# A change to a kernel

A Trainium2 kernel in raw Bass. Each change is traced through the code before it is run; then its result is given, and at the end why.

## The inputs

From the reference program:

~~~python
D_MODEL = 1024
BATCH = 1
SEQ = 1024
DEPTH = 2
DEC_BATCH = 8
DEC_SEQ = 8
PAST_LEN = 8192
PAGE_SIZE = 128
MLA_HEADS = 8
QK_NOPE = 64
QK_ROPE = 32
V_HEAD = 64
Q_LORA = 384
KV_LORA = 256
D_MLA = MLA_HEADS * V_HEAD
ROPE_THETA = 10000.0
ATTN_SCALE = (QK_NOPE + QK_ROPE) ** -0.5
Q_BLOCK = 128
D_CONV = 256
CONV_W = 3
R_HEADS = 4
R_HEAD = 64
D_R = R_HEADS * R_HEAD
W_LORA = 64
A_LORA = 64
SHIFT_W = 3 * D_R + W_LORA + A_LORA
GN_EPS = 64e-5
RMS_EPS = 1e-6
N_BRANCH = 3
SPLITS = (Q_LORA, KV_LORA, QK_ROPE, D_MLA,
          D_CONV, D_CONV, D_CONV, D_CONV,
          SHIFT_W, D_R,
          N_BRANCH * D_MODEL)
PROJ_W = Q_LORA + KV_LORA + QK_ROPE + D_MLA + 4 * D_CONV + SHIFT_W + D_R + N_BRANCH * D_MODEL
kernel_name = 'hybrid_mla_shortconv_rwkv7_step'
~~~

The reference program's inputs, by name, type and shape:

~~~text
x_prompt: float32 [1, 1024, 1024]
x_sample: float32 [8, 8, 1024]
cache_mla_ckv: float32 [2, 640, 128, 256]
cache_mla_kpe: float32 [2, 640, 128, 32]
state_conv: float32 [2, 8, 2, 256]
state_rwkv_shift: float32 [2, 8, 896]
state_rwkv: float32 [2, 8, 4, 64, 64]
page_table: int32 [8, 64]
c_prompt: float32 [1, 1024]
c_sample: float32 [8, 1024]
norm_g: float32 [2, 1024]
w_ada: float32 [2, 1024, 3072]
b_ada: float32 [2, 3072]
w_in: float32 [2, 1024, 6432]
q_norm_g: float32 [2, 384]
w_q_b: float32 [2, 384, 768]
kv_norm_g: float32 [2, 256]
w_uk: float32 [2, 256, 8, 64]
w_uv: float32 [2, 256, 8, 64]
w_mla_out: float32 [2, 512, 1024]
conv_w: float32 [2, 3, 256]
w_conv_out: float32 [2, 256, 1024]
rwkv_mu: float32 [2, 896]
rwkv_w0: float32 [2, 256]
rwkv_w2: float32 [2, 64, 256]
rwkv_a0: float32 [2, 256]
rwkv_a2: float32 [2, 64, 256]
rwkv_k_k: float32 [2, 256]
rwkv_k_a: float32 [2, 256]
rwkv_r_k: float32 [2, 4, 64]
rwkv_gn_g: float32 [2, 256]
rwkv_gn_b: float32 [2, 256]
w_rwkv_out: float32 [2, 256, 1024]
w_out: float32 [2, 1024, 1024]
final_norm_g: float32 [1024]
~~~

## The kernel

This version passes the check below. Parts that the changes do not touch are left out, as marked.

~~~python
from contextlib import ExitStack
import numpy as np
import concourse.bass as bass
from concourse import mybir
F32 = mybir.dt.float32
I32 = mybir.dt.int32
ALU = mybir.AluOpType
ACT = mybir.ActivationFunctionType
AX = mybir.AxisListType
P = 128
D_MODEL, SEQ, DEPTH = 1024, 1024, 2
BATCHES, STEPS = 8, 8
# ... lines 13 to 20 left out
R_HEADS, R_HEAD = 4, 64
ATTN_SCALE = QK ** -0.5
DECAY_RATE = float(np.exp(-0.5))
SAMPLE = BATCHES * STEPS
T = SEQ + SAMPLE
# ... lines 26 to 43 left out
CHUNK = 64
RB = 128
# ... lines 46 to 54 left out
def constants():
    r = np.arange(P)
    parts = {}
    parts["ident"] = np.eye(P)
    parts["ones"] = np.ones((P, P))
    s, t = r[:, None], r[None, :]
    parts["quarters"] = (s % 32 == t[:, 0:16]).astype(float)
    parts["page_rows"] = np.where((r[:, None] == r[None, :] // ROWS) & (r[:, None] < GROUP), float(ROWS), 0.0)
    parts["row_of"] = (r[:, None] % ROWS + np.arange(DEPTH)[None, :] * POOL * ROWS).astype(float)
    parts["head_ones"] = (r[:, None] // 64 == r[None, :] // 64).astype(float)
# ... lines 65 to 68 left out
        out[:n, :n] = same & (s < t)
        out[:n, n:] = same & (s <= t)
        return out
    def starts(n, chunk):
        return np.tile((np.arange(n) % chunk != 0).astype(float), (P, 2))
    s, t = r[:, None] % CHUNK, np.arange(CHUNK)[None, :]
    parts["pair_chunk"] = np.concatenate([s < t, s <= t], axis=1).astype(float)
# ... lines 76 to 82 stand in the diff
    for m in [m for m in MERGES if m < STEPS]:
        t, s = r[:, None], r[None, :]
        parts[f"below_{m}"] = ((t // (2 * m) == s // (2 * m)) & (t % (2 * m) >= m) & (s % (2 * m) < m)).astype(float)
    s, t = r[:, None], r[None, :]
    parts["minus_pairs"] = -((s // 2 == t // 2) & (s < t)).astype(float)
    parts["causal"] = np.where(r[None, :] <= r[:, None], 0.0, -1e30)
    parts["new_keys"] = np.where(np.arange(STEPS)[None, :] <= r[:, None] % STEPS, 0.0, -1e30)
    parts["other_half"] = ((t != s) & (t % 64 == s % 64)).astype(float)
    parts["both_halves"] = (t % 64 == s % 64).astype(float)
    parts["same_of_32"] = (t % 32 == s % 32).astype(float)
    parts["of_batch"] = (r[:, None] // STEPS == np.arange(BATCHES)[None, :]).astype(float)
    pos = np.concatenate([np.arange(SEQ), np.tile(PAGES * PAGE + np.arange(STEPS), BATCHES)]).astype(np.float32)
    half = ROPE // 2
    inv = np.float32(10000.0) ** (-np.arange(half, dtype=np.float32) / np.float32(half))
    ang = (pos[None, :] * inv.astype(np.float32)[:, None]).astype(np.float32)
    rot = np.zeros((P, T), np.float32)
# ... lines 99 to 101 left out
    parts["rotary"] = rot
    where, col = {}, 0
    for name, a in parts.items():
        where[name] = (col, a.shape[1])
        col += a.shape[1]
    return where, np.concatenate([a.astype(np.float32) for a in parts.values()], axis=1)
# ... lines 108 to 111 left out
    def done(self, instruction, name):
        assert self.at[name] == self.last + 1, (name, self.last)
        self.last += 1
        instruction.then_inc(self.sem, 1)
    def wait(self, engine, name):
        engine.wait_ge(self.sem, self.at[name])
# ... lines 118 to 123 left out
    def sb(self, name, shape, dtype=F32):
        return self.enter_context(self.nc.sbuf_tensor(f"{self.name}_{name}", shape, dtype))
    def bank(self, name, shape=(P, 512)):
        return self.enter_context(self.nc.psum_tensor(f"{self.name}_{name}", list(shape), F32))
# ... lines 128 to 141 left out
    sb = lambda name, shape, dt=F32: ctx.enter_context(nc.sbuf_tensor(name, shape, dt))
    n_tab = sum(w for _, w in table_where.values())
    s.tables = sb("tables", [P, n_tab])
    s.tab = {k: s.tables[:, a:a + w] for k, (a, w) in table_where.items()}
# ... lines 146 to 175 left out
class Modulation:
# ... lines 177 to 222 left out
    def gain(self, dve, l, done, count):
# ... lines 224 to 226 left out
        dve.tensor_tensor(gain[:], gain[:], self.s.vecs[:, g:g + KD].unsqueeze(2).to_broadcast([P, KD, 1 + BATCHES]), ALU.mult).then_inc(done, 1)
def start(nc, s):
# ... lines 229 to 233 left out
    with Phase(nc, "start") as ph:
# ... lines 235 to 259 left out
        with nc.Block() as block:
# ... lines 261 to 327 left out
            def _(act):
# ... lines 329 to 331 left out
                for i in range(N_TILES):
# ... lines 333 to 340 left out
                    act.activation(s.o_rw[:, :, t0:t0 + n], turned_view[:, 2:4, 0:n], ACT.Copy).then_inc(copied[1], 1)
                act.wait_ge(squared, N_TILES)
                act.activation(ms[:], ms[:], ACT.Sqrt, scale=1.0 / D_MODEL, bias=eps[:, 0:1]).then_inc(rooted, 1)
                for (bank, b0, n), tiles in zip(segments, (4, 8, 9)):
                    act.wait_ge(spread, tiles)
                    act.activation(rstd[:, b0:b0 + n], bank[:, 0:n], ACT.Copy).then_inc(kept, 1)
# ... lines 347 to 401 left out
class WeightStream:
# ... lines 403 to 421 left out
        half = ROPE // 2
# ... lines 423 to 427 left out
        half, chunks = ROPE // 2, []
# ... lines 429 to 437 left out
    def heads(self, name, l):
# ... lines 439 to 446 left out
    def wait(self, pe, c):
        pe.wait_ge(self.landed[c % self.NW], self.landed_at[c])
    def w(self, c, k):
        return self.ring[:, c % self.NW, k, :]
class Projection:
# ... lines 452 to 469 left out
    def bank(self, n, g):
        return self.banks[(NG * n + g) % len(self.banks)]
    def empty(self, act, n, g, out, func):
        act.wait_ge(self.multiplied, NG * n + g + 1)
        act.activation(out, self.bank(n, g)[:, 0:THIRDS[g][1]], func).then_inc(self.emptied, 1)
# ... lines 475 to 678 left out
def project_rwkv(nc, s, l, raw_p, raw_s, load_next):
    N_CHUNKS = 9
    R = SHIFT_W // P
    with Phase(nc, "rwp") as ph:
# ... lines 683 to 690 left out
        with nc.Block() as block:
# ... lines 692 to 723 left out
            def _(act):
                for n in range(N_CHUNKS):
                    for g, (t0, m) in enumerate(THIRDS):
# ... lines 727 to 730 left out
                        else:
                            act.wait_ge(pr.multiplied, NG * n + g + 1)
                            act.activation(raw_p[:, n, 1 + t0:1 + SEQ], pr.bank(n, g)[:, 0:PROMPT_END], ACT.Copy)
                            act.activation(raw_s[:, n, :, 1:], pr.bank(n, g)[:, PROMPT_END:m].rearrange("p (b t) -> p b t", t=STEPS),
                                           ACT.Copy).then_inc(pr.emptied, 1)
# ... lines 736 to 745 left out
class GateFiller:
    def __init__(self, ph, s, l, banks, orders):
        self.s, self.stream, self.first, self.banks, self.orders = s, s.stream, s.stream.first["gates", l], banks, orders
# ... lines 749 to 770 left out
    def empty(self, act, steps=None, name=None):
        before = [e for e in self.ended if steps is None or e < (self.orders.index(steps), steps.at[name])]
        for j in range(self.n_emptied, len(before)):
            m = THIRDS[j % NG][1]
            act.wait_ge(self.multiplied, j + 1)
            if j >= 3:
                act.wait_ge(self.stored[j % 3], 16 * (j // 3))
            act.activation(self.stage[j % 3][:, 0:m], self.banks[j % 2][:, 0:m], ACT.Copy).then_inc(self.emptied, 1)
        self.n_emptied = max(self.n_emptied, len(before))
# ... lines 780 to 790 left out
class SampleRecurrence:
    def __init__(self, ph, s, raw, state, wa, rows, tiles):
        N = SAMPLE
# ... lines 794 to 805 left out
        act_names = ["tanh", "sig_w", "sig_a", "p", "p_inv", "p_before", "p_left", "norm", "tok0", "std"]
        self.D, self.E, self.A = (Steps(ph.sem("sample_" + n), names) for n, names in (("dve", dve_names), ("pe", pe_names), ("act", act_names)))
# ... lines 808 to 811 left out
        self.sg, self.av, self.cum, self.before, self.left, self.pm, self.pinv = (short(n) for n in ("sg", "av", "cum", "before", "left", "pm", "pinv"))
        self.kk, self.k_new, self.b, self.tmp, self.tmp2, self.y = (short(n) for n in ("kk", "k_new", "b", "rk", "std", "y1"))
        self.bh, self.kh, self.bp, self.kp, self.bonus = (short(n) for n in ("bh", "kh", "bp", "kp", "bonus1"))
        self.tk, self.tv, self.tbp = tiles["tk"][0:N], tiles["tv"][0:N], tiles["tb"]
        self.ab, self.dk = ([tiles[n][0:N, p] for p in range(2)] for n in ("ab", "dk"))
        self.inv, self.inv_t, self.below, self.dv, self.u0, self.u = (tiles[n][0:N] for n in ("inv", "inv_t", "below", "dv", "u0", "u"))
        self.sq = tiles["inv"][:].rearrange("p h n -> p (h n)")[:, 0:2 * N].rearrange("p (c n) -> p c n", c=2)
        self.w_t, self.u_f = tiles["w_t"][:, 0], tiles["w_t"][:, 1]
# ... lines 820 to 823 left out
    def tensor(self, pe, rows_in, wa_in, first_products):
        s, N, D, E, A, X, state, wa = self.s, SAMPLE, self.D, self.E, self.A, self.X, self.state, self.wa
        mixed, kr, tk, tv, tbp, ab, dk = self.mixed, self.kr, self.tk, self.tv, self.tbp, self.ab, self.dk
        inv, inv_t, below, dv, u = self.inv, self.inv_t, self.below, self.dv, self.u
        HD, merges, ident = R_HEAD, self.merges, s.tab["ident"]
        par = lambda p: slice(64 * p, 64 * p + 64)
        heads = [(p, c) for p in range(2) for c in range(2)]
# ... lines 831 to 844 left out
        A.wait(pe, "tanh")
# ... lines 846 to 851 left out
        A.wait(pe, "sig_a")
# ... lines 853 to 870 left out
        D.wait(pe, "inv_t")
        A.wait(pe, "tok0")
# ... lines 873 to 876 left out
        D.wait(pe, "tok1")
        for m in merges:
            last = m == merges[-1]
            prev_m = "" if m == merges[0] else str(merges[merges.index(m) - 1])
            D.wait(pe, f"inv{prev_m}")
# ... lines 882 to 885 left out
            D.wait(pe, f"below{m}")
# ... lines 887 to 894 left out
        D.wait(pe, "bonus")
# ... lines 896 to 898 left out
        D.wait(pe, f"inv_t{merges[-1]}")
# ... lines 900 to 902 left out
        D.wait(pe, "dv")
# ... lines 904 to 907 left out
        D.wait(pe, "w_t")
# ... lines 909 to 953 left out
    def scalar(self, act, first_norm):
        s, N, D, E, A, X = self.s, SAMPLE, self.D, self.E, self.A, self.X
        bias = lambda name, c: vec(s, name, c)
        empty = lambda name: self.gates.empty(act, E, name)
# ... lines 958 to 968 left out
        A.done(act.activation(self.pm, self.cum, ACT.Exp, scale=-DECAY_RATE), "p")
        A.done(act.activation(self.pinv, self.cum, ACT.Exp, scale=DECAY_RATE), "p_inv")
        D.wait(act, "before")
        A.done(act.activation(self.before, self.before, ACT.Exp, scale=-DECAY_RATE), "p_before")
        D.wait(act, "left")
        A.done(act.activation(self.left, self.left, ACT.Exp, scale=-DECAY_RATE), "p_left")
# ... lines 975 to 977 left out
        E.wait(act, "tok0")
# ... lines 979 to 986 left out
    def scalar_end(self, act, eps):
        D, E, A, N = self.D, self.E, self.A, SAMPLE
# ... lines 989 to 991 left out
    def then(self, dve, instruction, name):
        self.D.done(instruction, name)
        self.D.wait(dve, name)
    def vector(self, dve, rows_in, first_mix):
        s, N, L, D, E, A, X, state = self.s, SAMPLE, STEPS, self.D, self.E, self.A, self.X, self.state
        mixed, cum, sg, before, left, pm, pinv = self.mixed, self.cum, self.sg, self.before, self.left, self.pm, self.pinv
        kk, k_new, b, tmp, tmp2, kr = self.kk, self.k_new, self.b, self.tmp, self.tmp2, self.kr
        ab, dk, inv, inv_t, below, u0, u, y = self.ab, self.dk, self.inv, self.inv_t, self.below, self.u0, self.u, self.y
        HD, merges, ident = R_HEAD, self.merges, s.tab["ident"]
        heads = [(p, c) for p in range(2) for c in range(2)]
        cols_of = lambda p, c: slice((2 * c + p) * HD, (2 * c + p + 1) * HD)
        par = lambda p: slice(64 * p, 64 * p + 64)
        tt, stt, ts_ = dve.tensor_tensor, dve.scalar_tensor_tensor, dve.tensor_scalar
        then = lambda instruction, name: self.then(dve, instruction, name)
# ... lines 1006 to 1024 left out
        A.wait(dve, "sig_w")
# ... lines 1026 to 1029 left out
        A.wait(dve, "sig_a")
        then(ts_(k_new, self.av, -1.0, None, ALU.add), "am")
        then(tt(k_new, k_new, vec_cols(s, "rwkv_k_a", N), ALU.mult), "k_new1")
        then(stt(out=k_new, in0=k_new, scalar=1.0, in1=k, op0=ALU.add, op1=ALU.mult), "k_new")
        A.wait(dve, "norm")
# ... lines 1035 to 1038 left out
        A.wait(dve, "p_before")
# ... lines 1040 to 1043 left out
        A.wait(dve, "p_left")
# ... lines 1045 to 1048 left out
        E.wait(dve, "tok1")
        D.done(dve.tensor_copy(self.tbp[:], X[3][:, 0:D_R]), "tok1")
# ... lines 1051 to 1060 left out
        E.wait(dve, "inv")
        D.done(dve.tensor_copy(inv, four_heads(2)), "inv")
        E.wait(dve, "bonus")
        D.done(tt(self.bonus, two(X[1][:, 2 * N:4 * N]), v, ALU.mult), "bonus")
        for m in merges:
            E.wait(dve, f"below{m}")
            D.done(tt(below, four_heads(3), s.tab[f"below_{m}"][0:N, 0:N].unsqueeze(1).to_broadcast([N, 4, N]), ALU.mult), f"below{m}")
            E.wait(dve, f"inv_t{m}")
            D.wait(dve, "inv_t")
# ... lines 1070 to 1072 left out
        E.wait(dve, "dv")
        D.done(dve.tensor_copy(self.dv, four_heads(1)), "dv")
        E.wait(dve, "w_t")
        D.done(ts_(self.w_t, two(X[4][:, 0:2 * N]), -1.0, None, ALU.mult), "w_t")
        E.wait(dve, "u0")
# ... lines 1078 to 1085 left out
        D.wait(dve, "u0")
# ... lines 1087 to 1101 left out
        for c in range(2):
            E.wait(dve, f"new_state{c}")
            D.done(tt(state[:, c], state[:, c], X[4 + c].rearrange("p (b i) -> p b i", i=HD), ALU.add), f"new_state{c}")
        E.wait(dve, "mean")
        then(stt(out=y, in0=two(X[4][:, 0:2 * N]), scalar=-1.0 / HD, in1=y, op0=ALU.mult, op1=ALU.add), "centred")
        D.done(tt(self.sq, y, y, ALU.mult), "sq")
    def vector_end(self, dve):
        s, y, std = self.s, self.y, self.tmp2
        o_rw = s.o_rw[:, :, SEQ:T]
        self.A.wait(dve, "std")
        self.then(dve, dve.reciprocal(std, std), "inv_std")
        self.then(dve, dve.tensor_tensor(y, y, std, ALU.mult), "normed")
# ... lines 1114 to 1116 left out
        self.then(dve, dve.tensor_tensor(y, y, self.bonus, ALU.add), "plus_bonus")
# ... lines 1118 to 1121 left out
def recurrences(nc, s, l, raw, raw_s, state, state_s, wa, wa_in, rows, rows_in):
    N, L, HD, NP = RB, CHUNK, R_HEAD, SEQ // RB
    par = lambda p: slice(64 * p, 64 * p + 64)
    heads = [(p, c) for p in range(2) for c in range(2)]
    cols_of = lambda p, c: slice((2 * c + p) * HD, (2 * c + p + 1) * HD)
# ... lines 1127 to 1131 left out
    act_names = [("norm", 0), ("tanh", 0)]
    for i in range(NP):
        more, past = i + 1 < NP, i > 0
        this = lambda *names: [(n, i) for n in names]
        ahead = lambda *names: [(n, i + 1) for n in names] if more else []
        behind = lambda *names: [(n, i - 1) for n in names] if past else []
        dve_names += this("scan", "before", "left", "am", "k_new1", "k_new", "b", "kt", "rt", "bh", "kh", "bp", "kp", "rk1", "rk",
                          "ab", "dk", "inv_t_0", "inv_t", "inv")
        dve_names += this("below2", "inv_t2", "inv2", "bonus") + ahead("mix1") + this("below4", "inv_t4", "inv4") + ahead("mix2") + this("dv")
        dve_names += this("below8", "inv_t8", "inv8") + ahead("mix3") + behind("centred")
        dve_names += this("below16", "inv_t16", "inv16") + ahead("kk_raw", "kk_sq") + behind("sq") + this("below32", "inv_t32")
        dve_names += this("u_0", "u0", "decayed0", "state1") + ahead(*norming) + this("u1", "decayed1", "state2") + behind(*closing) + this("y")
# ... lines 1144 to 1150 stand in the diff
    act_names += [("std", final)]
    with Phase(nc, "rwkv") as ph:
        mixed = ph.sb("mixed", [P, 7, N])
        th = ph.sb("th", [64, N])
        sg, av, cum, before, left = (ph.sb(n, [P, 2, N]) for n in ("sg", "av", "cum", "before", "left"))
        pm, pinv = ph.sb("pm", [P, 2, N]), ph.sb("pinv", [P, 2, N])
        kk, kk2, k_new, b, norm_buf, std = (ph.sb(n, [P, 2, N]) for n in ("kk", "kk2", "k_new", "b", "norm", "std"))
        rk, ysq = kk2, b
        y = [ph.sb(f"y{i}", [P, 2, N]) for i in range(2)]
        kr = ph.sb("kr", [P, 2, 2, N])
        bh, bp = (ph.sb(n, [P, 2, N]) for n in ("bh", "bp"))
        kh, kp = pinv, left
        bonus = [ph.sb(f"bonus{i}", [P, 2, N]) for i in range(2)]
# ... lines 1164 to 1174 stand in the diff
        D, E, A = Steps(ph.sem("dve"), dve_names), Steps(ph.sem("pe"), pe_names), Steps(ph.sem("act"), act_names)
        tiles = dict(mixed=mixed, th=th, kr=kr, sg=sg, av=av, cum=cum, before=before, left=left, pm=pm, pinv=pinv, kk=kk, k_new=k_new, b=b,
                     rk=kk2, std=std, y1=y[1], bh=bh, kh=kh, bp=bp, kp=kp, bonus1=bonus[1], tk=tk, tv=tv, tb=tb, ab=ab, dk=dk,
                     inv=inv, inv_t=inv_t, below=below, dv=dv, u0=u0, u=u, w_t=w_t)
        sample = SampleRecurrence(ph, s, raw_s, state_s, wa, rows, tiles)
        gates = GateFiller(ph, s, l, [ph.bank(f"gate_bank{i}") for i in range(2)], [sample.E, E])
        sample.banks(gates, T0, T1, A0, A1, half(Q, 0), half(Q, 1))
# ... lines 1182 to 1187 left out
        in_chunks = lambda a: a.rearrange("p c (h l) -> p (c h) l", l=L)
        bias = lambda name, c: vec(s, name, c)
        ident = s.tab["ident"]
        tok = lambda ch: slice(ch * L, (ch + 1) * L)
        at = lambda i, ch: (2 * i + ch) % 3
        with nc.Block() as block:
# ... lines 1194 to 1204 left out
            def _(pe):
                fill = lambda n=None: gates.fill(pe, n)
                def kk_norm(i):
                    D.wait(pe, ("kk_sq", i))
                    E.done(pe.matmul(A0[:, 2 * N:4 * N], s.tab["head_ones"], flat(kk2[:]), start=True, stop=True), ("kk_norm", i))
                def lora(i):
                    D.wait(pe, ("mix3", i))
                    A.wait(pe, ("tanh", i))
                    if i:
                        A.wait(pe, ("sig_a", i - 1))
                    for c in range(2):
                        pe.matmul(A0[:, c * N:(c + 1) * N], wa[0:64, c * P:(c + 1) * P], th[:], start=True, stop=True)
                        mm = pe.matmul(A1[:, c * N:(c + 1) * N], wa[64:P, c * P:(c + 1) * P], mixed[64:P, 6, :], start=True, stop=True)
                    E.done(mm, ("lora", i))
                def pairs(i, j):
                    lhs = (bh, kh)[j]
                    for c in range(2):
                        for ch in range(2):
                            for p in range(2):
                                mm = pe.matmul(half(Q, p)[tok(ch), (2 * j + c) * 2 * L:(2 * j + c + 1) * 2 * L], lhs[par(p), c, tok(ch)],
                                               kr[par(p), c, :, tok(ch)], start=True, stop=True)
# ... lines 1226 to 1228 left out
                def new_state_first(i):
                    A.wait(pe, ("tok1", i))
                    D.wait(pe, ("dk", i))
                    for c in range(2):
                        for p in range(2):
                            for ch in range(2):
                                pe.matmul(half(Q, ch)[par(p), 128 + c * HD:128 + (c + 1) * HD], tp[tok(ch), cols_of(p, c)],
                                          tv[tok(ch), cols_of(p, c)], start=(c == 0), stop=False, skip_group_check=True)
                def y1_first(i):
                    for h, (p, c) in enumerate(heads):
                        for ch in range(2):
                            pe.matmul(half(Q, ch)[par(p), 256 + c * L:256 + (c + 1) * L], tv[tok(ch), cols_of(p, c)],
                                      dk[tok(ch), p, c, 1, :], start=False, stop=False, skip_group_check=True)
                def y2(i, ch):
                    for c in range(2):
                        for p in range(2):
                            mm = pe.matmul(A1[par(p), c * N + ch * L:c * N + (ch + 1) * L],
                                           state[par(p), at(i, ch), c, :], kr[par(p), c, 1, tok(ch)], start=True, stop=True)
                    return mm
                def y1(i, ch):
                    for c in range(2):
                        for p in range(2):
# ... lines 1251 to 1260 stand in the diff
                    kk_norm(0)
                    lora(0)
                sample.tensor(pe, rows_in, wa_in, first_products)
                gates.steps = E
                for i in range(NP):
                    fill(23)
                    D.wait(pe, ("bh", i))
# ... lines 1268 to 1273 left out
                    for c in range(2):
                        pe.transpose(T0[:, c * P:(c + 1) * P], kr[:, c, 0, :], ident)
                        mm = pe.transpose(T0[:, D_R + c * P:D_R + (c + 1) * P], mixed[:, 4 + c, :], ident)
                    E.done(mm, ("tok0", i))
                    D.wait(pe, ("kp", i))
                    for c in range(2):
                        pe.transpose(T1[:, c * P:(c + 1) * P], bp[:, c, :], ident)
                        mm = pe.transpose(T1[:, D_R + c * P:D_R + (c + 1) * P], kp[:, c, :], ident)
                    E.done(mm, ("tok1", i))
                    D.wait(pe, ("rk", i))
                    head_sums(i, "bonus", A1[:, 2 * N:4 * N], "head_ones", rk)
                    fill(4)
                    for m in MERGES:
                        prev_m = "inv" if m == 2 else f"inv{m // 2}"
# ... lines 1288 to 1301 stand in the diff
                            head_sums(i - 1, "mean", A1[:, 0:2 * N], "head_ones", y[(i - 1) % 2])
                        elif m == 32:
                            if i + 1 < NP:
                                D.wait(pe, ("dv", i))
                                kk_norm(i + 1)
                            if i:
# ... lines 1308 to 1318 stand in the diff
                            y1_first(i)
                        elif m == 16:
                            if i:
                                D.wait(pe, ("centred", i - 1))
                                D.wait(pe, ("state2", i - 1))
                            y2(i, 0)
                    D.wait(pe, ("inv_t32", i))
                    for h, (p, c) in enumerate(heads):
                        for ch in range(2):
                            mm = pe.matmul(half(Q, ch)[par(p), c * L:(c + 1) * L], tk[tok(ch), cols_of(p, c)], inv_t[tok(ch), h, :],
# ... lines 1329 to 1337 stand in the diff
                    D.wait(pe, ("u_0", i))
                    for ch in range(2):
                        if ch:
                            D.wait(pe, ("state1", i))
                        for c in range(2):
                            for p in range(2):
                                mm = pe.matmul(half(T, p)[tok(ch), c * HD:(c + 1) * HD], w_t[par(p), ch, c, :], state[par(p), at(i, ch), c, :],
                                               start=True, stop=True)
                        E.done(mm, (f"ws{ch}", i))
                        if ch:
                            E.done(y2(i, 1), ("y2", i))
# ... lines 1349 to 1353 left out
                        for c in range(2):
                            for p in range(2):
                                mm = pe.matmul(half(Q, ch)[par(p), 128 + c * HD:128 + (c + 1) * HD], tb[tok(ch), cols_of(p, c)], u[tok(ch), 2 * p + c, :],
# ... lines 1357 to 1359 left out
                    if i + 1 < NP:
                        A.wait(pe, ("y2", i))
# ... lines 1362 to 1364 left out
                head_sums(final, "mean", A1[:, 0:2 * N], "head_ones", y[final % 2])
                for q in range(2):
                    sample.turn_back(pe, half(T, q), q, rows_turned)
# ... lines 1368 to 1371 left out
                head_sums(final, "var", A0[:, 0:2 * N], "head_ones", ysq)
                for c in range(2):
                    mm = pe.transpose(A1[0:64, c * P:(c + 1) * P], state[:, at(NP, 0), c, :], ident)
# ... lines 1375 to 1377 left out
            def _(act):
                empty = lambda step=None: gates.empty(act, E if step else None, step)
                def norm(i):
                    if i:
                        empty(("kk_norm", i))
                    E.wait(act, ("kk_norm", i))
                    A.done(act.activation(norm_buf[:], two(A0[:, 2 * N:4 * N]), ACT.Sqrt), ("norm", i))
                def tanh(i):
                    D.wait(act, ("mix3", i))
                    A.done(act.activation(th[:], mixed[0:64, 6, :], ACT.Tanh), ("tanh", i))
                def std_(i):
# ... lines 1389 to 1394 stand in the diff
                act.wait_ge(eps_set, 1)
                sample.scalar(act, first_norm)
                sample.scalar_end(act, eps)
                for i in range(NP):
                    empty(("lora", i))
                    E.wait(act, ("lora", i))
                    for c in range(2):
                        op = act.activation(sg[:, c, :], A0[:, c * N:(c + 1) * N], ACT.Sigmoid, bias=bias("rwkv_w0", c))
                    A.done(op, ("sig_w", i))
                    for c in range(2):
                        op = act.activation(av[:, c, :], A1[:, c * N:(c + 1) * N], ACT.Sigmoid, bias=bias("rwkv_a0", c))
                    A.done(op, ("sig_a", i))
                    D.wait(act, ("before", i))
                    A.done(act.activation(before[:], before[:], ACT.Exp, scale=-DECAY_RATE), ("p_before", i))
                    A.done(act.activation(pm[:], cum[:], ACT.Exp, scale=-DECAY_RATE), ("p", i))
                    A.done(act.activation(pinv[:], cum[:], ACT.Exp, scale=DECAY_RATE), ("p_inv", i))
                    D.wait(act, ("left", i))
                    A.done(act.activation(left[:], left[:], ACT.Exp, scale=-DECAY_RATE), ("p_left", i))
                    empty(("tok0", i))
                    E.wait(act, ("tok0", i))
                    act.activation(tk[:], T0[:, 0:D_R], ACT.Copy)
                    A.done(act.activation(tv[:], T0[:, D_R:2 * D_R], ACT.Copy), ("tok0", i))
# ... lines 1417 to 1427 stand in the diff
                                          ACT.Copy, scale=-1.0), ("w_t", i))
                    empty(("y2", i))
                    E.wait(act, ("y2", i))
                    if i >= 2:
                        D.wait(act, ("gated", i - 2))
                    A.done(act.activation(y[i % 2][:], two(A1[:, 0:2 * N]), ACT.Copy), ("y2", i))
                empty(("mean", final))
                std_(final)
                empty()
            @block.vector
            def _(dve):
                tt, stt, ts_ = dve.tensor_tensor, dve.scalar_tensor_tensor, dve.tensor_scalar
                def then(instruction, name, i):
                    D.done(instruction, (name, i))
                    D.wait(dve, (name, i))
                def mix(i, n):
                    if n == 0:
                        then(tt(mixed[:], prev(i), cur(i), ALU.subtract), "mix1", i)
# ... lines 1446 to 1452 left out
                def kk_end(i):
                    A.wait(dve, ("norm", i))
                    then(ts_(norm_buf[:], norm_buf[:], 1e-12, None, ALU.max), "norm_max", i)
                    then(dve.reciprocal(norm_buf[:], norm_buf[:]), "norm_inv", i)
                    then(tt(kk[:], kk[:], norm_buf[:], ALU.mult), "kk", i)
                def centre(i):
                    y_ = y[i % 2][:]
                    E.wait(dve, ("mean", i))
                    then(stt(out=y_, in0=two(A1[:, 0:2 * N]), scalar=-1.0 / HD, in1=y_, op0=ALU.mult, op1=ALU.add), "centred", i)
                def close(i):
                    y_ = y[i % 2][:]
                    o_rw = s.o_rw[:, :, i * N:(i + 1) * N]
                    A.wait(dve, ("std", i))
                    then(dve.reciprocal(std[:], std[:]), "inv_std", i)
                    then(tt(y_, y_, std[:], ALU.mult), "normed", i)
                    for c in range(2):
                        D.done(ts_(y_[:, c, :], y_[:, c, :], vec(s, "rwkv_gn_g", c), vec(s, "rwkv_gn_b", c), ALU.mult, ALU.add), (f"affine{c}", i))
                    D.wait(dve, ("affine1", i))
                    then(tt(y_, y_, bonus[i % 2][:], ALU.add), "plus_bonus", i)
# ... lines 1472 to 1480 left out
                for i in range(NP):
                    r, k, v = mixed[:, 0:2, :], mixed[:, 2:4, :], mixed[:, 4:6, :]
                    A.wait(dve, ("sig_w", i))
                    then(dve.tensor_tensor_scan(flat(cum[:]), s.tab["carry_prompt"], flat(sg[:]), 0.0, ALU.mult, ALU.add), "scan", i)
                    D.done(tt(before[:], cum[:], sg[:], ALU.subtract), ("before", i))
                    last = in_chunks(cum[:])[:, :, L - 1:L].to_broadcast([P, 4, L])
                    D.done(tt(in_chunks(left[:]), last, in_chunks(cum[:]), ALU.subtract), ("left", i))
                    A.wait(dve, ("sig_a", i))
                    then(ts_(k_new[:], av[:], -1.0, None, ALU.add), "am", i)
# ... lines 1490 to 1492 left out
                    A.wait(dve, ("p_before", i))
# ... lines 1494 to 1496 left out
                    A.wait(dve, ("p_inv", i))
                    D.done(tt(bh[:], b[:], pinv[:], ALU.mult), ("bh", i))
                    D.done(tt(kh[:], k_new[:], pinv[:], ALU.mult), ("kh", i))
                    A.wait(dve, ("p_left", i))
# ... lines 1501 to 1503 left out
                    D.done(tt(rk[:], rk[:], vec_cols(s, "rwkv_r_k", N), ALU.mult), ("rk", i))
                    E.wait(dve, ("pairs1", i))
                    for j, dst in enumerate((ab, dk)):
                        D.done(tt(dst[:].rearrange("p a c r t -> p a c (r t)"),
                                  Q[:].rearrange("p (a x) -> p a x", a=2)[:, :, 4 * L * j:4 * L * (j + 1)].rearrange("p a (c y) -> p a c y", c=2),
                                  s.tab["pair_chunk"].unsqueeze(1).unsqueeze(1).to_broadcast([P, 2, 2, 2 * L]), ALU.mult), (("ab", "dk")[j], i))
# ... lines 1510 to 1524 stand in the diff
                            E.wait(dve, ("bonus", i))
                            D.done(tt(bonus[i % 2][:], two(A1[:, 2 * N:4 * N]), v, ALU.mult), ("bonus", i))
                            D.wait(dve, ("bonus", i))
                        if i + 1 < NP:
                            if m <= 8:
                                mix(i + 1, (2, 4, 8).index(m))
                            elif m == 16:
# ... lines 1532 to 1538 stand in the diff
                            centre(i - 1)
# ... lines 1540 to 1546 stand in the diff
                                  T[tok(ch), :].rearrange("p (a x) -> p a x", a=2)[:, :, 0:2 * HD], ALU.add), (f"u{ch}", i))
                        pl = pm[:, :, (ch + 1) * L - 1:(ch + 1) * L].to_broadcast([P, 2, HD])
                        then(tt(state[:, at(i, ch + 1)], state[:, at(i, ch)], pl, ALU.mult), f"decayed{ch}", i)
                        E.wait(dve, (f"new_state{ch}", i))
                        then(tt(state[:, at(i, ch + 1)], state[:, at(i, ch + 1)], two(half(Q, ch)[:, 128:256]), ALU.add), f"state{ch + 1}", i)
                        if ch == 0 and i + 1 < NP:
                            kk_end(i + 1)
# ... lines 1554 to 1556 left out
                    A.wait(dve, ("y2", i))
                    y_ = y[i % 2][:].rearrange("p c (h t) -> p h c t", h=2)
                    then(tt(y_, y_,
                            Q[:].rearrange("p (h x) -> p h x", h=2)[:, :, 256:256 + 2 * L].rearrange("p h (c t) -> p h c t", c=2), ALU.add), "y", i)
                centre(final)
                D.done(tt(ysq[:], y[final % 2][:], y[final % 2][:], ALU.mult), ("sq", final))
                for q in range(2):
                    sample.keep_row(dve, half(T, q), q, rows_turned, rows_kept)
# ... lines 1565 to 1567 left out
                dve.tensor_copy(row_p, A1[0:64, 0:D_R]).then_inc(rows_kept, 1)
# ... lines 1569 to 1585 left out
def prompt_attention(nc, s, l, q_lat, q_pe, pages):
    NT, NP = SEQ // P, HEADS // 2
    half = ROPE // 2
# ... lines 1589 to 1599 left out
    with Phase(nc, "attn") as ph:
# ... lines 1601 to 1609 left out
        S = [ph.bank(f"s{i}", (P, 1024)) for i in range(2)]
# ... lines 1611 to 1618 left out
        with nc.Block() as block:
# ... lines 1620 to 1713 left out
            def _(act):
# ... lines 1715 to 1743 left out
                def keep_turned(a):
                    _, qt, i = tiles[a]
                    for f, four in enumerate(blocks(a)):
# ... lines 1747 to 1749 left out
                        act.activation(probs_t[:, a // 2 % 2, i, 4 * f * P:4 * f * P + n], R[j % 2][:, 0:n], ACT.Copy).then_inc(ring_read, 1)
# ... lines 1751 to 1769 left out
            def _(dve):
                cos, sin = s.tab["rotary"][64:96, :], s.tab["rotary"][96:128, :]
                def rope(r, step):
# ... lines 1773 to 1784 left out
                    else:
                        dve.wait_ge(roped, 6 * r + 3 * i + 3)
                        dve.tensor_copy(q_pe[64:96, :, 2 * r + i, :], q[64:96, SEQ:T].rearrange("p (b t) -> p b t", t=STEPS)).then_inc(q_pe_kept, 1)
# ... lines 1788 to 1854 left out
    def wait(self, engine, a):
        engine.wait_ge(self.c_in[a % self.NS], 16 * (a // self.NS + 1))
    def wait_rotary(self, engine, a):
        engine.wait_ge(self.pe_in[self.rotary(a)], 16 if a < self.EARLY else 16 * ((a - self.EARLY) // self.NE + 1))
def decode_attention(nc, s, l, q_lat, q_pe, q_rows, q_pe_rows, run, pages):
# ... lines 1860 to 1869 left out
    with Phase(nc, "dec") as ph:
# ... lines 1871 to 1882 left out
        S = ph.bank("s_bank", (P, 4 * 512))
# ... lines 1884 to 1893 left out
        with nc.Block() as block:
# ... lines 1895 to 2010 left out
            def _(act):
                for k in range(2):
                    for i in range(4):
                        act.wait_ge(repeated, 4 * k + i + 1)
                        act.activation(q_rows[:, 4 * k + i].rearrange("p b q -> p (b q)"), S[:, 512 * i:512 * i + 512],
                                       ACT.Copy).then_inc(repeat_read, 1)
                new_dve.wait(act, "shifted")
                new_act.done(act.activation(x[:], x[:], ACT.Exp, scale=ATTN_SCALE), "exp")
                for a in range(G):
# ... lines 2020 to 2027 left out
                    if a == 0:
                        for y, bank in enumerate(new_banks):
                            act.wait_ge(new_valued, y + 1)
                            act.activation(o_all[0:NQ, 2 * y:2 * y + 2].rearrange("p b c -> p (b c)"), bank[0:NQ, :], ACT.Copy).then_inc(new_kept, 1)
                    for i in range(2):
# ... lines 2033 to 2035 left out
                        act.activation(probs_t[:, 512 * i:512 * i + 512], PT[i][:], ACT.Copy).then_inc(probs_copied, 1)
# ... lines 2037 to 2110 left out
def join_halves_and_lift(nc, s, l, run):
    top_all, total_all, o_all = run
    with Phase(nc, "lift") as ph:
        wuv = ph.sb("wuv", [P, 2, D_MLA])
        top, weight, total, inv = (ph.sb(n, [P, BATCHES]) for n in ("top", "weight", "total", "inv"))
# ... lines 2116 to 2177 left out
        sb = lambda n, shape: keep.enter_context(nc.sbuf_tensor(f"att{l}_{n}", shape, F32))
# ... lines 2179 to 2414 left out
def final_norm(nc, s):
    n_tiles = SEQ // P + 1
    with Phase(nc, "final") as ph:
# ... lines 2418 to 2428 left out
        with nc.Block() as block:
            @block.sync
            def _(sp):
                sp.dma_start(g[:], s.ins["final_norm_g"].rearrange("(o d) -> o d", o=1).to_broadcast([P, D_MODEL])).then_inc(g_in, 16)
# ... lines 2433 to 2518 left out
~~~

## The check

Each version is built for the chip and then run in the instruction-level simulator with its race detector on. The run must end, and the outputs must be finite and agree with the reference within bounds. A version can fail by a data race, a semaphore race, a deadlock, NaN or inf, wrong values, a read of memory that it has not written, or a refusal by the build. The simulator fills memory that was never written with NaN and refuses most reads of bytes that still belong to an earlier tile. The race detector takes semaphore waits and drains, with what follows from them, as order. Queue order serves between TensorE's matmuls and transposes, except in the row-tile case below; on another engine it does not order a compute instruction's write after an earlier compute instruction's read, whatever the distance. It also counts as data races, when nothing orders them, two engines on one PSUM bank and 32-partition quadrant, reads included; two matmuls from different row tiles of one tiling mode into one bank and quadrant; and two Pool instructions in which different Q7 cores both read or both write the same 16 partitions, the cores being counted from each operand's start partition. A wait on an engine's compute instruction covers its earlier compute instructions. Most reads of SBUF or PSUM bytes last written under another tensor's name are refused, padding included.

## Change 1, to the kernel above

~~~diff
--- before.py
+++ after.py
@@ -76,7 +76,6 @@
     for m in MERGES:
         parts[f"chunk_below_{m}"] = ((s // (2 * m) == t // (2 * m)) & (s % (2 * m) >= m) & (t % (2 * m) < m)).astype(float)
     parts["chunk_minus_pairs"] = -((s // 2 == t // 2) & (s < t)).astype(float)
-    parts["chunk_ident"] = (s == t).astype(float)
     parts["pair_sample"] = pair_masks(SAMPLE, STEPS)
     parts["carry_prompt"] = starts(RB, CHUNK)
     parts["carry_sample"] = starts(SAMPLE, STEPS)
@@ -1144,7 +1143,8 @@
         pe_names += this("pairs0", "pairs1", "tok0", "tok1", "bonus")
         pe_names += this("below2", "inv_t2", "below4", "dv", "inv_t4", "below8") + behind("mean") + this("inv_t8", "below16", "inv_t16", "below32")
         pe_names += ahead("kk_norm") + behind("var") + this("inv_t32", "w_t", "u_0", "ws0", "new_state0", "ws1", "y2", "y1", "new_state1") + ahead("lora")
-        act_names += this("sig_w", "sig_a", "p_before", "p", "p_inv", "p_left", "tok0", "tok1") + behind("std") + ahead("norm", "tanh") + this("w_t", "y2")
+        act_names += this("sig_w", "sig_a", "p_before", "p", "p_inv", "p_left", "tok0", "tok1", "inv_x", "inv_x2", "inv_x4", "inv_x8", "inv_x16")
+        act_names += behind("std") + ahead("norm", "tanh") + this("inv_x32", "w_t", "y2")
     final = NP - 1
     dve_names += [("centred", final), ("sq", final)] + [(n, final) for n in closing]
     pe_names += [("mean", final), ("var", final)]
@@ -1164,11 +1164,13 @@
         tk, tv, tb, tp = (ph.sb(n, [P, D_R]) for n in ("tk", "tv", "tb", "tp"))
         ab, dk = (ph.sb(n, [P, 2, 2, 2, L]) for n in ("ab", "dk"))
         inv, inv_t, below = (ph.sb(n, [P, 4, L]) for n in ("inv", "inv_t", "below"))
+        inv_x = ph.sb("inv_x", [P, 2, L])
         dv, u = (ph.sb(n, [P, 4, HD]) for n in ("dv", "u"))
         u0 = dv
         w_t = ph.sb("w_t", [P, 2, 2, L])
         eps = ph.sb("eps", [P, 1])
-        A0, A1 = ph.bank("a0"), ph.bank("a1")
+        AB = ph.bank("a", (P, 1024))
+        A0, A1 = AB[:, 0:512], AB[:, 512:1024]
         T, Q = ph.bank("t", (P, 1024)), ph.bank("q", (P, 1024))
         T0, T1 = T[:, 0:512], T[:, 512:1024]
         half = lambda bank, i: bank[:, 512 * i:512 * i + 512]
@@ -1251,10 +1253,12 @@
                             mm = pe.matmul(half(Q, ch)[par(p), 256 + c * L:256 + (c + 1) * L], u[tok(ch), 2 * p + c, :], ab[tok(ch), p, c, 1, :],
                                            start=False, stop=True, skip_group_check=True)
                     return mm
+                def inv_of(p, c, ch):
+                    return inv_t[tok(ch), 2 * p + c, :] if ch == p else inv_x[par(p), c, :]
                 def head_dv(i):
                     for h, (p, c) in enumerate(heads):
                         for ch in range(2):
-                            mm = pe.matmul(A0[tok(ch), 2 * N + h * HD:2 * N + (h + 1) * HD], dk[tok(ch), p, c, 0, :],
+                            mm = pe.matmul(half(AB, ch)[par(p), 2 * N + c * HD:2 * N + (c + 1) * HD], dk[tok(ch), p, c, 0, :],
                                            tv[tok(ch), cols_of(p, c)], start=True, stop=True)
                     E.done(mm, ("dv", i))
                 def first_products():
@@ -1288,14 +1292,16 @@
                         D.wait(pe, (prev_m, i))
                         if m == 2:
                             A.wait(pe, ("tok0", i))
+                            A.wait(pe, ("tok1", i))
                         for h, (p, c) in enumerate(heads):
                             for ch in range(2):
-                                mm = pe.matmul(T0[tok(ch), h * L:(h + 1) * L], ab[tok(ch), p, c, 0, :], inv[tok(ch), h, :], start=True, stop=True)
+                                mm = pe.matmul(half(T, ch)[par(p), c * L:(c + 1) * L], ab[tok(ch), p, c, 0, :], inv[tok(ch), h, :], start=True, stop=True)
                         E.done(mm, (f"below{m}", i))
                         fill(2)
                         if m == 2:
                             new_state_first(i)
                         elif m == 4:
+                            D.wait(pe, ("bonus", i))
                             head_dv(i)
                         elif m == 8 and i:
                             A.wait(pe, ("sig_a", i))
@@ -1308,11 +1314,11 @@
                                 D.wait(pe, ("sq", i - 1))
                                 head_sums(i - 1, "var", A0[:, 0:2 * N], "head_ones", ysq)
                         D.wait(pe, (f"below{m}", i))
-                        if m == 2:
-                            A.wait(pe, ("tok1", i))
-                        for h in range(4):
+                        A.wait(pe, ("inv_x" if m == 2 else f"inv_x{m // 2}", i))
+                        for p, c in heads:
                             for ch in range(2):
-                                mm = pe.matmul(T1[tok(ch), h * L:(h + 1) * L], below[tok(ch), h, :], inv_t[tok(ch), h, :], start=True, stop=True)
+                                mm = pe.matmul(half(T, p)[tok(ch), (2 + c) * L:(3 + c) * L], below[par(p), 2 * ch + c, :], inv_of(p, c, ch),
+                                               start=True, stop=True)
                         E.done(mm, (f"inv_t{m}", i))
                         fill(3)
                         if m == 2:
@@ -1329,9 +1335,10 @@
                                            start=False, stop=True, skip_group_check=True)
                     E.done(mm, ("w_t", i))
                     D.wait(pe, ("dv", i))
-                    for h in range(4):
+                    A.wait(pe, ("inv_x32", i))
+                    for p, c in heads:
                         for ch in range(2):
-                            mm = pe.matmul(T1[tok(ch), h * HD:(h + 1) * HD], inv_t[tok(ch), h, :], dv[tok(ch), h, :], start=True, stop=True)
+                            mm = pe.matmul(half(T, p)[tok(ch), (2 + c) * HD:(3 + c) * HD], inv_of(p, c, ch), dv[par(p), 2 * ch + c, :], start=True, stop=True)
                     E.done(mm, ("u_0", i))
                     fill(3)
                     A.wait(pe, ("w_t", i))
@@ -1389,6 +1396,14 @@
                     empty(("var", i))
                     E.wait(act, ("var", i))
                     A.done(act.activation(std[:], two(A0[:, 0:2 * N]), ACT.Sqrt, scale=1.0 / HD, bias=eps[:, 0:1]), ("std", i))
+                def cross(i, m):
+                    name = "inv_t" if m is None else f"inv_t{m}"
+                    if m is not None:
+                        empty((name, i))
+                    D.wait(act, (name, i))
+                    for p in range(2):
+                        op = act.activation(inv_x[par(p)], inv_t[tok(1 - p), 2 * p:2 * p + 2, :], ACT.Copy)
+                    A.done(op, ("inv_x" if m is None else f"inv_x{m}", i))
                 def first_norm():
                     norm(0)
                     tanh(0)
@@ -1417,11 +1432,14 @@
                     E.wait(act, ("tok1", i))
                     act.activation(tb[:], T1[:, 0:D_R], ACT.Copy)
                     A.done(act.activation(tp[:], T1[:, D_R:2 * D_R], ACT.Copy), ("tok1", i))
+                    for m in (None, 2, 4, 8, 16):
+                        cross(i, m)
                     if i:
                         std_(i - 1)
                     if i + 1 < NP:
                         norm(i + 1)
                         tanh(i + 1)
+                    cross(i, 32)
                     empty(("w_t", i))
                     E.wait(act, ("w_t", i))
                     A.done(act.activation(w_t[:].rearrange("p h c t -> p h (c t)"), Q[:].rearrange("p (h x) -> p h x", h=2)[:, :, 0:2 * L],
@@ -1510,15 +1528,17 @@
                     D.wait(dve, ("ab", i))
                     then(tt(inv_t[:], ab[:].rearrange("p a c r t -> p (a c) r t")[:, :, 0, :],
                             s.tab["chunk_minus_pairs"].unsqueeze(1).to_broadcast([P, 4, L]), ALU.mult), "inv_t_0", i)
-                    then(tt(inv_t[:], inv_t[:], s.tab["chunk_ident"].unsqueeze(1).to_broadcast([P, 4, L]), ALU.add), "inv_t", i)
+                    then(tt(inv_t[:], inv_t[:], s.tab["both_halves"][:, 0:L].unsqueeze(1).to_broadcast([P, 4, L]), ALU.add), "inv_t", i)
                     D.done(dve.transpose(inv[:].rearrange("p h t -> p (h t)"), inv_t[:].rearrange("p h t -> p (h t)")), ("inv", i))
-                    four = lambda bank: bank[:, 0:4 * L].rearrange("p (h t) -> p h t", h=4)
+                    both = lambda k: T[:].rearrange("p (a x) -> p a x", a=2)[:, :, 2 * k * L:2 * (k + 1) * L]
+                    as_two = lambda a: a.rearrange("p (a c) t -> p a (c t)", a=2)
                     for m in MERGES:
                         E.wait(dve, (f"below{m}", i))
-                        D.done(tt(below[:], four(T0), s.tab[f"chunk_below_{m}"].unsqueeze(1).to_broadcast([P, 4, L]), ALU.mult), (f"below{m}", i))
+                        D.done(tt(below[:].rearrange("p (a c) t -> p a c t", a=2), both(0).rearrange("p a (c t) -> p a c t", c=2),
+                                  s.tab[f"chunk_below_{m}"].unsqueeze(1).unsqueeze(1).to_broadcast([P, 2, 2, L]), ALU.mult), (f"below{m}", i))
                         E.wait(dve, (f"inv_t{m}", i))
                         D.wait(dve, ("inv", i))
-                        then(tt(inv_t[:], inv_t[:], four(T1), ALU.subtract), f"inv_t{m}", i)
+                        then(tt(as_two(inv_t[:]), as_two(inv_t[:]), both(1), ALU.subtract), f"inv_t{m}", i)
                         if m < 32:
                             D.done(dve.transpose(inv[:].rearrange("p h t -> p (h t)"), inv_t[:].rearrange("p h t -> p (h t)")), (f"inv{m}", i))
                         if m == 2:
@@ -1532,7 +1552,7 @@
                                 kk_start(i + 1)
                         if m == 4:
                             E.wait(dve, ("dv", i))
-                            D.done(dve.tensor_copy(dv[:], A0[:, 2 * N:4 * N].rearrange("p (h n) -> p h n", h=4)), ("dv", i))
+                            D.done(dve.tensor_copy(as_two(dv[:]), AB[:].rearrange("p (a x) -> p a x", a=2)[:, :, 2 * N:2 * N + 2 * HD]), ("dv", i))
                         if i == 0 and m == 8:
                             sample.vector_end(dve)
                         if i and m == 8:
@@ -1540,7 +1560,7 @@
                         if i and m == 16:
                             D.done(tt(ysq[:], y[(i - 1) % 2][:], y[(i - 1) % 2][:], ALU.mult), ("sq", i - 1))
                     E.wait(dve, ("u_0", i))
-                    then(ts_(u0[:], four(T1), -1.0, None, ALU.mult), "u_0", i)
+                    then(ts_(as_two(u0[:]), both(1), -1.0, None, ALU.mult), "u_0", i)
                     for ch in range(2):
                         E.wait(dve, (f"ws{ch}", i))
                         D.done(tt(u[tok(ch)].rearrange("p (a c) n -> p a (c n)", a=2), u0[tok(ch)].rearrange("p (a c) n -> p a (c n)", a=2),
~~~

### Trace

1. Diff in order.
- `chunk_ident` is removed from the tables.
- `act_names` gains `inv_x`, `inv_x2` to `inv_x16`, then `inv_x32` after `tanh`.
- `inv_x` [P,2,64] is new. A0 and A1 become halves of one two-bank tensor `AB`.
- `inv_of` is new. `head_dv` now writes `half(AB, ch)[par(p), 256 + 64c ...]`, so both A banks.
- `below{m}` writes `half(T, ch)[par(p), 64c ...]`, and the A wait on `tok1` moves ahead of it. A D wait on `bonus` comes before `head_dv`.
- `inv_t{m}` and `u_0` write `half(T, p)[tok(ch), 128 + 64c ...]` after an A wait on `inv_x...`.
- ACT gains `cross` at six points.
- DVE takes the identity from `both_halves`, and reads T through `both(0)` and `both(1)`. The `dv` copy reads both halves of AB.

2. Does the identity keep its values? `both_halves` is `t % 64 == s % 64`. With columns 0:64 that is partition % 64 == column, which is what `chunk_ident` held with s = r % 64. No printed line still uses the removed name.

3. Do the layouts agree? For p=0, c=1, ch=1, `below` goes to bank 1, partitions 0-63, columns 64:128. `both(0)` reads bank a=1 into `below[0:64, 2*1+1]`. The mask rows are taken mod 64, so they suit either half. The next product takes `below[par(0), 3]` and `inv_of(0,1,1) = inv_x[par(0), 1]`. `cross` wrote that from `inv_t[tok(1), 0:2]`, whose index 1 is head h=2p+c=1. The result is bank 0, partitions 64-127, columns 192:256. `both(1)` adds it to `as_two(inv_t)` at a=0, c=1, which is head 1, chunk 1. With ch == p, `inv_t[tok(ch)]` is already on par(p). Both operands share a row tile in every case.

4. `dv`: `head_dv` puts (p, c, ch) in bank ch on par(p). The copy puts it in `dv[par(p), 2*ch+c]`, and `u_0` reads exactly that, with output in bank p on tok(ch). `u0` is then indexed 2p+c on tok(ch), as `u{ch}` expects. The values hold.

5. Row tiles: `below` uses row tile ch into bank ch, `inv_t` uses row tile p into bank p, and `ws` likewise bank p. T bank 0 therefore receives only row tile 0 and bank 1 only row tile 1 from these half-height products. `head_dv` gives A0 row tile 0 and A1 row tile 1. `lora` does likewise: `wa[0:64]` into A0 and `wa[64:P]` into A1. No pair from different row tiles meets in those banks.

6. `inv_x` hazards. Can ACT overwrite it while PE reads? `cross(i, m)` waits for D `inv_t{m}`, and DVE took that after E `inv_t{m}`, the reader. Can DVE overwrite `inv_t` while ACT copies? DVE's `inv_t{2m}` waits for E `inv_t{2m}`, issued after PE's wait on A `inv_x{m}`. The last copy, `inv_x32`, is awaited before `u_0`, and DVE awaits `u_0` before the next block. `inv_x` is written in both halves before its first read. A partition-shifted ACT copy has one input and SBUF output; its operands start at 0 or 64.

7. Name order and cycles on ACT. The calls run tok1, inv_x, 2, 4, 8, 16, std, norm, tanh, inv_x32, w_t, which matches the list. `cross(16)` needs E `inv_t16`, which comes before `kk_norm(i+1)` and `var(i-1)` on PE. PE's `inv_t32` needs only `inv_x16`. `cross(i, m)` empties the gate groups ended before `inv_t{m}` before it blocks. No cycle appears in the printed lines; the body of `fill` is left out.

8. T bank against DVE. PE writes `inv_t{m}` only after D `below{m}`, and `below{2m}` only after D `inv{m}`, which follows DVE's read of `both(1)`. The first `below2` would now hit T1 while ACT reads `tok1`; the moved A wait on `tok1` precedes it.

9. A banks at m=4. `head_dv` now enters A1, where DVE reads `bonus` from columns 256:512. The new D wait on `bonus` closes that. ACT's reads for `sig_w` and `sig_a` of this i precede `tok0` and `tok1`, which PE has awaited.

10. A banks after m=4: what follows the `dv` copy's new read of A1? DVE runs, for i=1: `below4`, `inv_t4`, `inv4`, then `mix(i + 1, 1)` as `mix2`, then `E.wait(dve, ("dv", i))` and `tensor_copy(as_two(dv[:]), AB[:]...[:, :, 2 * N:2 * N + 2 * HD])`. That reads A1 columns 256:384 on all 128 partitions. PE at m=8 waits for `prev_m` = `inv4`, issues `below8` and `fill(2)`, then `A.wait(pe, ("sig_a", i))` and `head_sums(i - 1, "mean", A1[:, 0:2 * N], ...)`. The `mean` matmul writes A1 columns 0:256, the same bank and all four quadrants.

11. Does anything order that write after the copy? D `inv4` is two steps before D `dv`, with `mix2` between. `sig_a(i)` is far earlier on ACT. The A wait on `inv_x4` stands after `mean`, and `inv_x4` follows only `inv_t4` anyway. PE's first D wait on `dv` is at m=32, before `kk_norm(i + 1)`. Could `fill(2)` imply it through ACT? ACT after `inv_x4` is inside `cross(i, 8)`, whose D wait on `inv_t8` needs PE to have passed `mean`; anything ACT completes before that depends on D steps up to `inv4` only. The body of `head_sums` is left out, but its printed calls put their waits outside. The copy must wait only for E `dv`, which precedes `mean`, so neither side orders the other.

12. Before the change, `dv` sat wholly in A0 and `mean` in A1, so no wait was needed. The PSUM page of the Trainium skill says collision goes by bank and quadrant even at disjoint columns, for a TensorE write against a VectorE read. This pair is that case.

13. First and last trips. At i=0 the branch `m == 8 and i` is skipped, so the pair is absent. It occurs for i=1 to 7; at i=7 there is no `mix2`, but `dv` still follows `inv4`. The A0 writers at m=32, `kk_norm` (D `dv`) and `var` (D `sq`), are ordered; at i=7 `var` stands on `sq`, after `dv`. From i=1 on, `y2(i, 0)` at m=16 waits for `centred`, also after `dv`.

14. Weighing: the values, layouts, row tiles and ACT chain come out consistent. The unordered pair in bank A1, PE's `mean` against DVE's `dv` copy, exists from i=1 on every schedule and nothing printed closes it. No build refusal or hang is seen ahead of it. The forecast is a data race reported as a PSUM bank conflict.

Verdict before the run: it fails with a data race (chance of passing: 5 in 100).

### Result

The version failed with a data race.

~~~text
PsumBankConflict: PSUM bank conflict (core 0): DVE READ(rwkv7_a) and the earlier PE WRITE(rwkv7_a) both use PSUM bank 1, partitions 0-31, and nothing orders them: the earlier instruction is PE instruction #1455 and engine DVE is only synchronized with PE instructions through #1441.
Prior Instruction I-2816 :  PE Matmult wait:S[rwkv7_act]>=22 out=[dt.float32@rwkv7_a_set+512:[[1024, 128], [1, 256]]] in=[dt.float32@rwkv7_y0_set:[[256, 128], [1, 256]], dt.float32@tables_set+402:[[3554, 128], [1, 128]]] start_tensor_calc=True stop_tensor_calc=True tile_size=(128, 128) tile_position=(0, 0)  update:S[rwkv7_pe]++1
Current Instruction I-5732 : DVE TensorCopy wait:S[rwkv7_pe]>=37 out=[dt.float32@rwkv7_dv_set:[[256, 128], [1, 256]]] in=[dt.float32@rwkv7_a_set+256:[[1024, 128], [512, 2], [1, 128]]]  update:S[rwkv7_dve]++1
~~~

## Trying a fix

Steps 10 and 11 found this: DVE's `dv` copy, I-5732, reads bank 1 of `rwkv7_a` beside PE's `mean` matmul, I-2816, #1455, while DVE knows PE only through #1441. The repair can put D `dv` before `mean`; the PE branch at m == 8 has the place.

~~~diff
--- before.py
+++ after.py
@@ -1305,4 +1305,5 @@
                             head_dv(i)
                         elif m == 8 and i:
+                            D.wait(pe, ("dv", i))
                             A.wait(pe, ("sig_a", i))
                             head_sums(i - 1, "mean", A1[:, 0:2 * N], "head_ones", y[(i - 1) % 2])
~~~

The wait orders `mean` after the completed `dv` copy for i = 1 to 7. The copy needs E `dv`, issued at m == 4, and DVE reaches it before waiting for `below8`, so no cycle shows. No semaphore count moves. At i = 0, `y2(0, 0)` is already behind D `inv8`. The risk is a second fault hidden in left-out lines or in the new ACT copies; the traced chains make a pass likely. Chance of passing: 87 in 100.

The patched version passed the check.

The pass confirms that PE's wait on D `dv` before `mean` orders the pair and brings no deadlock in the simulator; the patched version was not run on a chip. It cures the fault and keeps the whole change. It gives up the overlap of `mean` with `mix2` and the `dv` copy. The wait could also stand just before `below8`, where it would hold those products back too.

## Why change 1 failed

The deciding rule is that one PSUM bank and quadrant counts as shared whatever the columns. It stands in the check and in the Trainium skill's PSUM page, which measured a TensorE write against a VectorE read as a chip error with wrong data, so an overlap in time would harm a chip.

The trace in hindsight. The forecast was right, and steps 10 to 12 decided it.

Step 5 is false where it says "No pair from different row tiles meets in those banks". `y2` with p=0 writes A1 partitions 0-63 from row tile 0, where `head_dv` with ch=1 writes from row tile 1. What first separates them, at i=0 too, is PE's wait on D `inv4` ahead of the `below8` products at m=8, since DVE makes `inv4` after its wait on E `inv_t4`, whose products PE issues after `head_dv`.

Step 3 says that `both(1)` is added to `as_two(inv_t)`; the code uses `ALU.subtract`, as before the change, so the layout argument stands.

Step 7 leaned on the left-out body of `fill`, and step 11 on that of `head_sums`. The message settles step 11: nothing in that body orders the pair. The pass of the patched version settles in the simulator that no deadlock lay there, and it bears out the layouts of steps 3 and 4.

To carry over. When a product's output is spread from one PSUM bank over two, list every other access, read or write, to the same quadrants of the newly used bank, before the product and up to and beyond its evacuating copy, disjoint columns included. For each one from another engine, or from another row tile of the same tiling mode, find what orders it with the product or the copy it can meet.
